# A change to a kernel

A Trainium2 kernel in raw Bass. Each change is traced through the code before it is run; then its result is given, and at the end why.

## The inputs

From the reference program:

~~~python
D_MODEL = 1024
BATCH = 1
SEQ = 512
DEPTH = 2
MEM_LEN = 256
D_POOL = D_MODEL // 2
POOL_WINDOWS = (2, 4, 8, 16)
N_POOL_GROUPS = len(POOL_WINDOWS)
POOL_GROUP_DIM = D_POOL // N_POOL_GROUPS
D_SG = D_MODEL // 2
N_SG_HEADS = 4
SG_HEAD_DIM = D_SG // N_SG_HEADS
CHUNK = 128
D_CONV = D_MODEL
CONV_WIDTH = 3
N_XHEADS = 4
XHEAD_DIM = D_MODEL // N_XHEADS
N_GROUPS = 4
EXPERTS_PER_GROUP = 8
N_EXPERTS = N_GROUPS * EXPERTS_PER_GROUP
TOP_K_INNER = 2
D_EXPERT = 512
DISPATCH_BLOCK = 128
N_EVEN = (DEPTH + 1) // 2
N_ODD = DEPTH // 2
ALPHA = (2.0 * DEPTH) ** 0.25
BETA = (8.0 * DEPTH) ** -0.25
LN_EPS = 1e-5
kernel_name = "hybrid_pool_sgate_shortconv_hmoe_deepnorm"
_drawn_inputs = setup_inputs
def setup_inputs(seed: int = 0) -> dict:
    key = jax.random.key(seed)
    ks = iter(jax.random.split(key, 40))
    f32 = jnp.float32
    D = D_MODEL
    def nrm(shape, scale):
        return jax.random.normal(next(ks), shape, f32) * scale
    d_in_even = D_POOL + 2 * D_SG
    return {
        "x": nrm((BATCH, SEQ, D), 1.0),
        "mem": nrm((BATCH, MEM_LEN, D), 1.0),
        "w_in_even": nrm((N_EVEN, D, d_in_even), D ** -0.5),
        "w_pool": nrm((N_EVEN, N_POOL_GROUPS, POOL_GROUP_DIM, POOL_GROUP_DIM), POOL_GROUP_DIM ** -0.5),
        "pool_scale": 1.0 + nrm((N_EVEN, D_POOL), 0.1),
        "ln_v_g": 1.0 + nrm((N_EVEN, D_SG), 0.02),
        "ln_v_b": nrm((N_EVEN, D_SG), 0.02),
        "w_spatial": nrm((N_EVEN, N_SG_HEADS, CHUNK, CHUNK), CHUNK ** -0.5),
        "b_spatial": 1.0 + nrm((N_EVEN, N_SG_HEADS, CHUNK), 0.1),
        "w_out_even": nrm((N_EVEN, D_POOL + D_SG, D), (D_POOL + D_SG) ** -0.5 * BETA),
        "w_in_odd": nrm((N_ODD, D, 3 * D_CONV), D ** -0.5),
        "conv_w": nrm((N_ODD, D_CONV, CONV_WIDTH), CONV_WIDTH ** -0.5),
        "conv_b": nrm((N_ODD, D_CONV), 0.02),
        "w_out_odd": nrm((N_ODD, D_CONV, D), D_CONV ** -0.5 * BETA),
        "wq_x": nrm((DEPTH, D, D), D ** -0.5),
        "wk_x": nrm((DEPTH, D, D), D ** -0.5),
        "wv_x": nrm((DEPTH, D, D), D ** -0.5 * BETA),
        "wo_x": nrm((DEPTH, D, D), D ** -0.5 * BETA),
        "ln_g": 1.0 + nrm((DEPTH, 3, D), 0.02),
        "ln_b": nrm((DEPTH, 3, D), 0.02),
        "wr_group": nrm((DEPTH, D, N_GROUPS), D ** -0.5),
        "br_group": nrm((DEPTH, N_GROUPS), 0.01),
        "wr_expert": nrm((DEPTH, N_GROUPS, D, EXPERTS_PER_GROUP), D ** -0.5),
        "br_expert": nrm((DEPTH, N_GROUPS, EXPERTS_PER_GROUP), 0.01),
        "w1": nrm((DEPTH, N_EXPERTS, D, D_EXPERT), D ** -0.5),
        "w3": nrm((DEPTH, N_EXPERTS, D, D_EXPERT), D ** -0.5),
        "w2": nrm((DEPTH, N_EXPERTS, D_EXPERT, D), D_EXPERT ** -0.5 * BETA),
    }
def setup_inputs(seed=0):
    import zlib
    import numpy as np
    out = dict(_drawn_inputs(seed))
    spreads = {}
    factors = {'ln_v_g': 24.374,
     'ln_v_b': 22.972,
     'conv_b': 5.206,
     'br_group': 47.615,
     'br_expert': 7.54,
     'b_spatial': 3.417}
    for name, (base, spread) in spreads.items():
        noise = np.random.default_rng([zlib.crc32(name.encode()), seed]).standard_normal(out[name].shape)
        drawn = base * np.exp(spread * noise) if base else spread * noise
        out[name] = __import__('jax').numpy.asarray(drawn.astype(out[name].dtype))
    for name, factor in factors.items():
        out[name] = (out[name] * factor).astype(out[name].dtype)
    return out
~~~

## The kernel

This version passes the check below. Parts that the changes do not touch are left out, as marked.

~~~python
from contextlib import ExitStack
import concourse.bass as bass
from concourse import mybir
F32, F32R, I32 = mybir.dt.float32, mybir.dt.float32r, mybir.dt.int32
ALU, ACT, AX = mybir.AluOpType, mybir.ActivationFunctionType, mybir.AxisListType
P = 128
D = 1024
KD = D // P
S = 512
TT = S // P
MEM = 256
MT = MEM // P
HALF = 512
SG_HEADS = 4
HEADS, HEAD_DIM = 4, 256
WINDOWS = (2, 4, 8, 16)
PAD = max(WINDOWS)
GROUPS, PER_GROUP = 4, 8
EXPERTS = GROUPS * PER_GROUP
# ... lines 20 to 25 left out
SLOTS = 64
PAIRS = EXPERTS // 2
MORE_BLOCKS = 2 * S // SLOTS
# ... lines 29 to 32 left out
RING = 6
RAW = 2
SPLIT_HALVES = 2
BANKS = 8
PAIR_TILES = 6
# ... lines 38 to 44 stand in the diff
def schedule():
    jobs, stream = {}, []
    count = [0]
    def job(*name):
        jobs[name] = count[0]
        count[0] += 1
        return jobs[name]
    def tile(kind, what, l, c, *last):
        stream.append((kind, (what, l, c), jobs.get(last)))
# ... lines 54 to 70 left out
    def xt_jobs(site, ts):
        for t in ts:
            for g in range(2):
                job("xt", site, t, g)
# ... lines 75 to 85 stand in the diff
            for g in range(4):
                job("pool_y", g)
# ... lines 88 to 129 left out
            v_tile(1, 0)
            first_pair(l, (2, 3))
# ... lines 132 to 142 stand in the diff
        for t in range(TT):
            for c in range(2):
                job("sum", l, t, c)
        if l + 1 < DEPTH:
            xt_jobs(3 * l + 3, range(TT))
    return jobs, stream
def place_tiles(jobs, stream):
    uses, release = [0] * RING, [None] * RING
    tile_slots, splits, moe_uses = {}, {}, {}
    raws = 0
    for kind, name, last in stream:
        if kind in ("split", "whole"):
            slot = raws % RAW
            raws += 1
            free = release[slot]
            if kind == "split":
                number = len(splits)
# ... lines 160 to 165 left out
        elif kind == "moe":
            l, j = name[1:]
            slot = TILE_SLOT[j]
            moe_uses.setdefault(l, {})[slot] = uses[slot]
            free = release[slot]
        elif kind == "ahead":
            tile_slots[name] = (None, None, ("filled", last))
            continue
# ... lines 174 to 180 stand in the diff
        tile_slots[name] = (slot, uses[slot], free)
    return tile_slots, splits, moe_uses
def count_highs():
    done, total = {}, 0
    for l in range(DEPTH):
        for step, n in ((("xt", 3 * l), 2 * TT), (("mix", l), TT if l else KD), (("mem", l), 0 if l else 1), (("xt", 3 * l + 1), 2 * TT), (("o", l), KD)):
# ... lines 187 to 189 left out
class Signals:
    def __init__(self, landed, filled, drained, gathered, silu, index_ready, stored, pool_step,
                 job0, slot_uses, ahead, runs, pair0, pairs):
        self.landed, self.filled, self.drained = landed, filled, drained
        self.gathered, self.silu, self.index_ready, self.stored = gathered, silu, index_ready, stored
        self.pool_step = pool_step
        self.ahead = ahead
        self.job0, self.slot_uses, self.pair0, self.pairs = job0, slot_uses, pair0, pairs
        self.rounds = pairs // 2
        self.runs = runs
# ... lines 200 to 204 left out
    def bank(self, j):
        return (self.job0 + j) % BANKS
    def wait_filled(self, eng, j, p, before=0):
        eng.wait_ge(self.filled[self.bank(j)], (self.job0 + j) // BANKS + 1 - before + p)
    def wait_drained(self, eng, j, p, before=0):
        eng.wait_ge(self.drained[self.bank(j)], (self.job0 + j) // BANKS + 1 - before + p)
def trunk(nc, x, mem, w_in_even, w_pool, pool_scale, ln_v_g, ln_v_b, w_spatial, b_spatial,
          w_out_even, w_in_odd, conv_w, conv_b, w_out_odd, wq_x, wk_x, wv_x, wo_x,
          ln_g, ln_b, wr_group, br_group, wr_expert, br_expert, w1, w3, w2, out):
    jobs, stream = schedule()
    tile_slots, splits, moe_uses = place_tiles(jobs, stream)
    highs_done = count_highs()
    with ExitStack() as ctx:
        def sb(name, shape, dt=F32):
            return ctx.enter_context(nc.sbuf_tensor(name, shape, dt))
        def sem(name):
            return ctx.enter_context(nc.semaphore(name))
# ... lines 222 to 229 left out
        area_x = sb("area_x", [P, 4096])
# ... lines 231 to 233 left out
        area_b = sb("area_b", [P, 4160])
# ... lines 235 to 239 left out
        x_hi, x_lo = parts("x_hi", area_x_at, KD, S), parts("x_lo", area_a_at, KD, S)
        o_hi, o_lo = parts("o_hi", area_a_at, KD, S), parts("o_lo", area_b_at, KD, S)
        area_kv = sb("area_kv", [P, 4096])
# ... lines 243 to 247 left out
        before = sb("before", [P, P])
# ... lines 249 to 263 left out
        iota_e = sb("iota_e", [P, EXPERTS])
        first_more = sb("first_more", [P, EXPERTS])
# ... lines 266 to 273 left out
        upper = sb("upper", [P, 1])
        gather_index = [sb(f"gather_index{u}", [P, 1], I32) for u in range(2)]
# ... lines 276 to 282 stand in the diff
        at = area_b[:, 0:4 * (PAD + S)].rearrange("p (g s) -> p g s", g=4)
        ut = area_b[:, 4 * (PAD + S):4 * (PAD + S) + 4 * S].rearrange("p (g s) -> p g s", g=4)
        cgt = work[:, :, :].rearrange("p a (m s) -> p (a m) s", m=2)
        zct = area_e[:, 0:4 * (S + 2)].rearrange("p (m s) -> p m s", m=4)
        pt = area_x[:, :].rearrange("p (h m s) -> p h m s", h=HEADS, m=MT)
        vn = area_kv[:, 0:2048].rearrange("p (t c) -> p t c", t=TT)
        dt_ = area_kv[:, 2048:4096].rearrange("p (g s) -> p g s", g=4)
        kt = area_kv[:, 0:2048].rearrange("p (n m) -> p n m", n=KD)
        va = area_kv[:, 2048:4096].rearrange("p (m d) -> p m d", m=MT)
        wpool = area_e[:, 0:512].rearrange("p (g d) -> p g d", g=4)
        wst = area_e[:, 512:1024].rearrange("p (h i) -> p h i", h=SG_HEADS)
        bsp = area_e[:, 1024:1536].rearrange("p (h i) -> p h i", h=SG_HEADS)
# ... lines 295 to 302 stand in the diff
        def small(n):
            used[0] += n
            assert used[0] <= 2 * D
            return flat[:, used[0] - n:used[0]]
# ... lines 307 to 312 left out
        oh = [small(TT * EXPERTS).rearrange("p (t e) -> p t e", t=TT) for _ in range(2)]
        chosen = small((TT + 1) * EXPERTS)
        ranks = small(TT * EXPERTS + EXPERTS)
        rank_i = small(TT * EXPERTS).bitcast(I32).rearrange("p (t e) -> p t e", t=TT)
        rank_hi = small(TT * EXPERTS).bitcast(I32).rearrange("p (t e) -> p t e", t=TT)
# ... lines 318 to 327 stand in the diff
        xg = [area_b[:, 0:1024], area_b[:, 2048:3072]]
        xgt = area_b[:, 1024:2048].rearrange("p (k s) -> p k s", k=KD)
# ... lines 330 to 339 left out
        landed = [sem(f"slot_landed{n}") for n in range(RING)]
        filled = [sem(f"bank_filled{n}") for n in range(BANKS)]
        drained = [sem(f"bank_drained{n}") for n in range(BANKS)]
        w_hi_set = sem("w_hi_set")
# ... lines 344 to 351 stand in the diff
        gb_landed = sem("gb_landed")
        router_landed = sem("router_landed")
# ... lines 354 to 360 stand in the diff
        rstd_ready = sem("rstd_ready")
        x_ready = sem("x_ready")
# ... lines 363 to 384 left out
        index_ready = [[sem(f"index_ready{u}{b}") for b in "ab"] for u in range(2)]
        stored = [[sem(f"stored{u}{b}") for b in "ab"] for u in range(2)]
# ... lines 387 to 393 stand in the diff
                                [sem(f"{m}_drained{n}") for n in range(BANKS)],
                                [sem(f"{m}_gathered{u}") for u in range(2)], sem(f"{m}_silu"),
                                [[sem(f"{m}_index{u}{b}") for b in "ab"] for u in range(2)],
                                [[sem(f"{m}_stored{u}{b}") for b in "ab"] for u in range(2)],
                                sem(f"{m}_step"), BANKS, [0] * RING, (0,) * PAIR_TILES, 0, PAIRS, MORE_PAIRS))
        def wait_filled(eng, *name):
            eng.wait_ge(filled[jobs[name] % BANKS], jobs[name] // BANKS + 1)
        def wait_drained(eng, *name):
            eng.wait_ge(drained[jobs[name] % BANKS], jobs[name] // BANKS + 1)
        def bank(*name):
            return ps[:, jobs[name] % BANKS, :]
        def is_drained(*name):
            return drained[jobs[name] % BANKS], 1
        def tile_view(slot, k):
            return ring[:, slot, 0:k * (KD * HALF // k)].rearrange("p (k n) -> p k n", k=k)
        split_chunks = KD // SPLIT_HALVES
        def split_number(what, l, c):
            return splits[what, l, c][0]
        def wait_pair_free(eng, number):
# ... lines 413 to 417 left out
        def _(sp):
# ... lines 419 to 422 left out
            source = {}
# ... lines 424 to 433 left out
            def wait_free(free):
                if free and free[0] == "filled":
                    sp.wait_ge(filled[free[1] % BANKS], free[1] // BANKS + 1)
                elif free:
                    sp.wait_ge(w_lo_set, SPLIT_HALVES * (free[1] + 1))
            def expert_rows(w, l, e, k):
                return w[l, bass.ds(e, 1)].rearrange("o (p k) n -> p (o k) n", k=k)
            def load_expert(l, sig, j, blocks):
                a, b = blocks
                w, e, k = ((w1, a, 8), (w3, a, 8), (w1, b, 8), (w3, b, 8), (w2, a, 4), (w2, b, 4))[j]
                slot = TILE_SLOT[j]
                sp.dma_start(tile_view(slot, k), expert_rows(w, l, e, k)).then_inc(sig.landed[slot], 16)
            def load_pair(l, sig, i, blocks, js=range(PAIR_TILES)):
                for j in js:
                    sig.wait_filled(sp, TILE_LAST[j], i, before=1)
                    load_expert(l, sig, j, blocks)
            def wait_stored(sig):
                for u in range(2):
                    for b in range(2):
                        sp.wait_ge(sig.stored[u][b], 16 * (sig.stored0 + sig.rounds))
            def load_outputs(l):
# ... lines 455 to 464 stand in the diff
                    slot, _, free = tile_slots[name]
                    wait_free(free)
                    sp.dma_start(tile_view(slot, KD), source[name]).then_inc(landed[slot], 16)
                    if name == ("cg", 1, 0):
                        load_outputs(0)
                elif kind == "moe":
                    wait_free(tile_slots[name][2])
# ... lines 472 to 480 stand in the diff
                    count = sp.value_load(more[0:1, 0:1], min_val=0, max_val=MORE_BLOCKS - 1)
                    with sp.If(count > 0):
                        with sp.Fori(0, MORE_PAIRS) as i:
                            a = sp.value_load(more[0:1, bass.ds(2 * i + 1, 1)], min_val=0, max_val=EXPERTS - 1)
                            b = sp.value_load(more[0:1, bass.ds(2 * i + 2, 1)], min_val=0, max_val=EXPERTS - 1)
                            load_pair(l, rest[l], i, (a, b))
                        for j in set(TILE_LAST):
                            rest[l].wait_filled(sp, j, MORE_PAIRS - 1)
# ... lines 489 to 491 left out
            for t in range(TT):
                sp.wait_ge(x_ready, TT * (3 * DEPTH - 1) + t + 1)
                sp.dma_start(out[0, t * P:(t + 1) * P, :], xs[:, t, :]).then_inc(out_stored, 16)
            sp.wait_ge(out_stored, 16 * TT)
        @block.tensor
        def _(pe):
# ... lines 498 to 505 left out
            def weights(what, l, c):
                slot, uses, _ = tile_slots[what, l, c]
                pe.wait_ge(landed[slot], 16 * uses)
                return tile_view(slot, KD)
            known = set()
            def split_product(dst, tile, x_known, operands, w_low_last=False):
                number = split_number(*tile)
                passes = ((0, 0), (1, 0), (0, 1)) if w_low_last else ((0, 0), (0, 1), (1, 0))
                for n, (x_low, w_low) in enumerate(passes):
                    if n == 0 or x_low:
                        x_known(x_low)
                    for k in range(KD):
                        if k % split_chunks == 0 and not x_low and (number, w_low, k) not in known:
                            known.add((number, w_low, k))
                            pe.wait_ge(w_lo_set if w_low else w_hi_set, SPLIT_HALVES * number + k // split_chunks + 1)
# ... lines 521 to 524 left out
            def columns(name, tile, m, x_known):
                turn = split_number(*tile) % 2
                dst, done = begin(*name)
                split_product(dst, tile, x_known, lambda k, x_low, w_low: (
                    (w_hi, w_lo)[w_low][turn][:, k, m * P:(m + 1) * P], (x_hi, x_lo)[x_low][:, k, :])).then_inc(done, 1)
            def rows(name, tile, parts_, t, x_known, w_low_last=False):
                turn = split_number(*tile) % 2
                dst, done = begin(*name)
                split_product(dst, tile, x_known, lambda k, x_low, w_low: (
                    parts_[x_low][:, k, t * P:(t + 1) * P], (w_hi, w_lo)[w_low][turn][:, k, :]), w_low_last)\
                    .then_inc(done, 1)
            def mem_known(low):
# ... lines 537 to 551 stand in the diff
            def transposes(name, pieces):
                dst, done = begin(*name)
                for q, piece in enumerate(pieces):
                    mm = pe.transpose(dst[:, q * P:(q + 1) * P], piece, ident[:, :])
                mm.then_inc(done, 1)
            def transpose_x(site, ts):
                for t in ts:
                    if site:
                        pe.wait_ge(x_ready, TT * (site - 1) + t + 1)
                    else:
                        pe.wait_ge(x_landed[t], 16)
                    for g in range(2):
                        transposes(("xt", site, t, g), [xs[:, t, (4 * g + q) * P:(4 * g + q + 1) * P] for q in range(4)])
            def wait_xt(site, ts=range(TT)):
                for t in ts:
                    for g in range(2):
                        wait_drained(pe, "xt", site, t, g)
# ... lines 569 to 575 left out
            def split_keys(c):
                turn = split_number("k", 0, c) % 2
# ... lines 578 to 597 left out
            def values(l, c):
                w = weights("v", l, c)
                for m in range(MT):
                    dst, done = begin("v", l, c, m)
                    for k in range(KD):
                        mm = pe.matmul(dst, memt[:, k, m * P:(m + 1) * P], w[:, k, :], start=(k == 0), stop=(k == KD - 1))
# ... lines 604 to 610 stand in the diff
                pe.wait_ge(tril_set, 1)
                transposes(("wst",), [wst[:, h, :] for h in range(SG_HEADS)])
# ... lines 613 to 628 left out
                def mixed(low, t, c):
                    if (t, c) != ROWS_ORDER[0]:
                        return
                    if not low:
                        pe.wait_ge(hi_set, highs_done["mix", 0])
# ... lines 634 to 638 left out
            def odd_mixer():
# ... lines 640 to 643 left out
                def mixed(low, t, c):
                    if c == 0:
                        if not low:
                            pe.wait_ge(hi_set, highs_done["xt", 3] + t + 1)
# ... lines 648 to 659 left out
            def attention(l):
# ... lines 661 to 686 left out
                def mixed(low, t, c):
                    if (t, c) != ROWS_ORDER[0]:
                        return
                    if not low:
                        pe.wait_ge(hi_set, highs_done["o", l])
# ... lines 692 to 695 left out
            def route(l, t):
# ... lines 697 to 719 left out
            def pair(sig, u, i):
                p = 2 * i + u
# ... lines 722 to 729 stand in the diff
                def bank_of(j):
                    sig.wait_drained(pe, j, p, before=1)
# ... lines 732 to 766 left out
            def experts(l):
# ... lines 768 to 775 left out
                with pe.If(count > 0):
                    for j in range(BANKS):
                        main[l].wait_drained(pe, j, PAIRS - 1)
# ... lines 779 to 786 left out
            def sums(l):
                pe.wait_ge(diag_set, l + 1)
                for t in range(TT):
                    for c in range(2):
                        dst, _ = begin("sum", l, t, c)
                        pe.matmul(dst, diag[:, 2 * TT, :], xs[:, t, c * HALF:(c + 1) * HALF], start=True, stop=False)
                for t in range(TT):
                    pe.wait_ge(y_landed[t], 16 * (l + 1))
                    for c in range(2):
                        n = jobs["sum", l, t, c] % BANKS
                        for e in range(2):
                            mm = pe.matmul(ps[:, n, :], diag[:, 2 * t + e, :],
# ... lines 799 to 805 stand in the diff
                else:
                    odd_mixer()
# ... lines 808 to 833 left out
        def _(act):
            def drain(name, dst, src, func=ACT.Copy, **how):
                wait_filled(act, *name)
# ... lines 837 to 844 stand in the diff
                             bank("xt", site, t, g).rearrange("p (q s) -> p q s", q=4))
            def copy_xt(site, ts):
                for t in ts:
                    for g in range(2):
                        name = ("xt", site, t, g)
                        drain(name, xt[:, 4 * g:4 * g + 4, t * P:(t + 1) * P],
                              bank(*name).rearrange("p (q s) -> p q s", q=4))
            def split_weights(what, l, c):
# ... lines 853 to 860 stand in the diff
                for j in range(2):
                    n = 4 * c + 2 * j
                    drain(("k", l, c, j), kt[:, n:n + 2, :], bank("k", l, c, j).rearrange("p (q m) -> p q m", q=2))
            def values(l, c):
# ... lines 865 to 871 stand in the diff
                split_weights("gate_u", 0, 0)
                for m in range(4):
                    drain(("pool_a", m), at[:, m, PAD:PAD + S], bank("pool_a", m))
                split_weights("mix", 0, 0)
                for m in range(4):
                    drain(("gate_u", m), ut[:, m, :], bank("gate_u", m), ACT.Gelu_apprx_tanh)
                drain(("wst",), wst[:, :, :], bank("wst").rearrange("p (h i) -> p h i", h=SG_HEADS))
# ... lines 879 to 886 left out
                for m in range(MT):
                    for g in range(2):
                        drain(("memt", m, g), memt[:, 4 * g:4 * g + 4, m * P:(m + 1) * P],
# ... lines 890 to 895 left out
            def odd_mixer():
                split_weights("z", 1, 0)
                for c in range(2):
                    for m in range(4):
                        if c:
                            wait_drained(act, "z", 0, m)
                        drain(("cg", c, m), cgt[:, m, :], bank("cg", c, m))
# ... lines 903 to 912 left out
            def attention(l):
                split_weights("q", l, 1)
                for m in range(4):
                    drain(("q", l, 0, m), qt[:, m, :], bank("q", l, 0, m))
                split_weights("wo", l, 0)
                for m in range(4):
                    drain(("q", l, 1, m), qt[:, 4 + m, :], bank("q", l, 1, m))
# ... lines 920 to 928 left out
                for j in range(8):
                    t, hp = j // 2, j % 2
                    drain(("pt", l, j), pt[:, 2 * hp:2 * hp + 2, :, t * P:(t + 1) * P],
# ... lines 932 to 952 left out
            def experts(l):
                with act.Fori(0, main[l].rounds) as i:
                    for u in range(2):
                        pair(main[l], u, i)
                act.wait_ge(more_known, l + 1)
                count = act.value_load(more[0:1, 0:1], min_val=0, max_val=MORE_BLOCKS - 1)
                with act.If(count > 0):
                    with act.Fori(0, rest[l].rounds) as i:
# ... lines 961 to 967 stand in the diff
                    split_weights("k", 0, 1)
                    keys(0, 0)
# ... lines 970 to 972 left out
                    values(0, 0)
# ... lines 974 to 979 stand in the diff
                copy_xt(3 * l + 2, range(3))
# ... lines 981 to 995 left out
        def _(dve):
# ... lines 997 to 999 left out
            def link(ins):
                steps[0] += 1
                ins.then_inc(dve_step, 1)
                dve.wait_ge(dve_step, steps[0])
            def measure(parts):
                turn = norms[0] % 2
# ... lines 1006 to 1009 left out
                dve.tensor_scalar(var_eps[turn][:, :], mean_var[turn][:, 1:2], LN_EPS, None, ALU.add).then_inc(var_ready, 1)
                norms[0] += 1
                return norms[0]
            def normalize(row, norm):
                turn = (norm - 1) % 2
# ... lines 1015 to 1017 left out
            def low(hi, lo, src):
                highs[0] += 1
                dve.wait_ge(hi_set, highs[0])
                return dve.tensor_tensor(lo, src, hi.bitcast(F32), ALU.subtract)
            def low_xt(site, t):
                for g in range(2):
                    cols = (slice(None), slice(4 * g, 4 * g + 4), slice(t * P, (t + 1) * P))
                    low(x_hi[cols], x_lo[cols], bank("xt", site, t, g).rearrange("p (q s) -> p q s", q=4))\
                        .then_inc(*is_drained("xt", site, t, g))
            def split_weights(what, l, c):
                number = split_number(what, l, c)
                slot, uses, _ = tile_slots[what, l, c]
                wait_pair_free(dve, number)
                for n in range(SPLIT_HALVES):
                    ks = slice(n * split_chunks, (n + 1) * split_chunks)
                    dve.wait_ge(w_hi_set, SPLIT_HALVES * number + n + 1)
                    dve.tensor_tensor(w_lo[number % 2][:, ks, :], tile_view(slot, KD)[:, ks, :],
                                      w_hi[number % 2][:, ks, :].bitcast(F32), ALU.subtract).then_inc(w_lo_set, 1)
            def layer_norm(site, residual, ahead=False, between=lambda t: None):
# ... lines 1037 to 1040 left out
                def end(t, begun):
                    pieces, norm = begun
                    turn = (norm - 1) % 2
                    if t == 0:
                        dve.wait_ge(gb_landed, 32 * (site + 1))
# ... lines 1046 to 1051 left out
                    for signal, value in read[t][len(pieces):]:
                        dve.wait_ge(signal, value)
                    dve.wait_ge(rstd_ready, norm)
                    dve.scalar_tensor_tensor(out=xs[:, t, :], in0=xs[:, t, :], scalar=rstd[turn][:, 0:1], in1=gb[:, 1, :],
                                             op0=ALU.mult, op1=ALU.add).then_inc(x_ready, 1)
# ... lines 1057 to 1067 left out
                dve.wait_ge(x_ready, TT * (site + 1))
# ... lines 1069 to 1092 left out
            def even_mixer():
# ... lines 1094 to 1098 left out
                for t in range(TT):
                    wait_drained(dve, "gate_v", t)
# ... lines 1101 to 1103 left out
                    dve.tensor_tensor(v, v, lnvb, ALU.add).then_inc(vn_ready, 1)
                split_weights("gate_u", 0, 0)
                for g, w in enumerate(WINDOWS):
                    wait_drained(dve, "pool_a", g)
                    src, span, turn = at[:, g, :], 1, 0
                    while span < w:
                        dst = work[:, turn, 0:PAD + S]
                        link(dve.tensor_tensor(dst[:, 2 * span - 1:], src[:, 2 * span - 1:], src[:, span - 1:PAD + S - span], ALU.add))
                        src, span, turn = dst, 2 * span, 1 - turn
# ... lines 1113 to 1115 left out
                    head = src[:, PAD:PAD + w - 1]
                    link(dve.tensor_tensor(head, head, inv_count[:, 0:w - 1], ALU.mult))
                    dve.tensor_tensor(dt_[:, g, 0:w - 1], head, a[:, 0:w - 1], ALU.subtract).then_inc(pooled, 1)
                    dve.wait_ge(pooled, g + 1)
                split_weights("mix", 0, 0)
                for g in range(4):
                    highs[0] += 1
                    dve.wait_ge(hi_set, highs[0])
# ... lines 1124 to 1126 left out
                def low_gated(h):
                    low(x_hi[:, 4 + h, :], x_lo[:, 4 + h, :], work[:, h % 2, 0:S]).then_inc(mixt_ready, 1)
                for h in range(SG_HEADS):
# ... lines 1130 to 1139 left out
                    dve.tensor_tensor(gate, gate, ut[:, h, :], ALU.mult).then_inc(gated, 1)
# ... lines 1141 to 1144 left out
                low(mem_hi[:, :, :], mem_lo[:, :, :], memt[:, :, :]).then_inc(mem_lo_set, 1)
            def odd_mixer():
                split_weights("z", 1, 0)
                link(dve.memset(zct[:, :, 0:2], 0.0))
                for c in range(2):
# ... lines 1150 to 1156 left out
                    for m in range(4):
# ... lines 1158 to 1165 left out
                        dve.tensor_tensor(conv, bank("bg", c, m), conv, ALU.mult).then_inc(*is_drained("bg", c, m))
# ... lines 1167 to 1169 left out
                for t in range(TT):
                    cols = (slice(None), slice(None), slice(t * P, (t + 1) * P))
                    low(x_hi[cols], x_lo[cols], mixt[cols]).then_inc(mixt_ready, 1)
                split_weights("mix", 1, 1)
            def attention(l):
                def find_max(j):
                    wait_filled(dve, "s", l, j)
                    link(dve.tensor_reduce(smax[:, j % 2, :], bank("s", l, j).rearrange("p (h m) -> p h m", h=2), AX.X, ALU.max))
                    dve.tensor_scalar(nsmax[:, j % 2, :], smax[:, j % 2, :], -SCALE, None, ALU.mult).then_inc(smax_ready, 1)
# ... lines 1179 to 1191 left out
                for n in range(8):
                    low(o_hi[:, n, :], o_lo[:, n, :], bank("o", l, n)).then_inc(*is_drained("o", l, n))
                split_weights("wo", l, 1)
            def first_of(cands, values, top, iota, least, onehot):
                shape = list(values.shape)
# ... lines 1197 to 1201 left out
            def take_logits(l, ts):
                for t in ts:
                    wait_filled(dve, "route", l, t)
                    dve.tensor_tensor(logits[:, t, :], bank("route", l, t)[:, 0:NROUTE], br[:, :], ALU.add)\
                       .then_inc(*is_drained("route", l, t))
            def router(l):
                take_logits(l, (2, 3))
                for t in range(TT):
                    wait_drained(dve, "route", l, t)
# ... lines 1211 to 1219 left out
                first_of(cand, lm, v0, iota_e[:, :], scr, oh[0])
                link(dve.scalar_tensor_tensor(out=lm, in0=oh[0], scalar=-3 * BIG, in1=lm, op0=ALU.mult, op1=ALU.add))
                link(dve.tensor_reduce(v1, lm, AX.X, ALU.max))
                first_of(cand, lm, v1, iota_e[:, :], scr, oh[1])
                link(dve.memset(chosen[:, TT * EXPERTS:], 0.0))
# ... lines 1225 to 1230 stand in the diff
                wait_drained(dve, "rank", l)
                rank_t = ranks[:, 0:TT * EXPERTS].rearrange("p (t e) -> p t e", t=TT)
                link(dve.tensor_copy(rank_i, rank_t))
                link(dve.tensor_scalar(extra_i, ranks[:, TT * EXPERTS:], float(SLOTS - 1), None, ALU.add))
                shift = SLOTS.bit_length() - 1
# ... lines 1236 to 1247 stand in the diff
                link(dve.tensor_tensor(slot, slot, rank_hi, ALU.add))
                link(dve.tensor_tensor(slot, slot, iota_e[:, :].unsqueeze(1).broadcast_to(rows), ALU.add))
                link(dve.scalar_tensor_tensor(out=slot, in0=rank_i, scalar=float(SLOTS), in1=slot, op0=ALU.mult, op1=ALU.add))
                for c in range(2):
                    link(dve.tensor_tensor(cand, oh[c], slot, ALU.mult))
# ... lines 1253 to 1256 left out
                half = [P, 2 * TT, SLOTS]
# ... lines 1258 to 1271 left out
                   .then_inc(rows_known, 1)
                dve.tensor_scalar(from_row[SLOTS:P, :], raw[SLOTS:P, 1:BLOCKS:2], 1, None, ALU.logical_shift_right)\
# ... lines 1274 to 1280 stand in the diff
                dve.wait_ge(gate_exp_ready, 2 * (l + 1))
                link(dve.tensor_reduce(gsum, exp_g, AX.X, ALU.add))
                link(dve.scalar_tensor_tensor(out=gsum, in0=dexp, scalar=1.0, in1=gsum, op0=ALU.add, op1=ALU.mult))
                link(dve.reciprocal(scr, gsum))
                link(dve.tensor_copy(gates[:, :, 0:1], scr.unsqueeze(2)))
# ... lines 1286 to 1289 left out
                dve.tensor_scalar(diag[:, 2 * TT, :], ident[:, :], ALPHA, None, ALU.mult).then_inc(diag_set, 1)
# ... lines 1291 to 1302 left out
            def experts(l):
                with dve.Fori(0, main[l].rounds) as i:
                    for u in range(2):
                        pair(main[l], u, i)
                dve.wait_ge(more_known, l + 1)
                count = dve.value_load(more[0:1, 0:1], min_val=0, max_val=MORE_BLOCKS - 1)
                with dve.If(count > 0):
# ... lines 1310 to 1318 stand in the diff
                if l == 0:
# ... lines 1320 to 1345 left out
        def _(pool):
            sets = [0]
            norms = [0]
            def link(ins):
                sets[0] += 1
                ins.then_inc(pool_set, 1)
                pool.wait_ge(pool_set, sets[0])
            def powers(n):
                for _ in range(n):
                    turn = norms[0] % 2
                    norms[0] += 1
                    pool.wait_ge(var_ready, norms[0])
                    pool.tensor_tensor(rstd[turn][:, :], var_eps[turn][:, :], minus_half[:, :], ALU.pow).then_inc(rstd_ready, 1)
            def load_gb(site):
                if site:
                    pool.wait_ge(x_ready, TT * site)
# ... lines 1362 to 1373 left out
                pool.dma_start(wr[:, :, 0:GROUPS], wr_group[l].rearrange("(k p) g -> p k g", p=P)).then_inc(router_landed, 16)
            def load_biases(l):
# ... lines 1376 to 1389 stand in the diff
                pool.wait_ge(rows_known, 3 * (l + 1))
                pool.wait_ge(x_stored, 16 * TT * (l + 1))
# ... lines 1392 to 1440 left out
            pool.affine_select(out=ident[:, :], in_=ident[:, :], compare_op=ALU.not_equal, fill=1.0, base=0,
                               pattern=[[-1, P]], channel_multiplier=1).then_inc(ident_set, 1)
            link(pool.memset(ones[:, :], 1.0))
            pool.affine_select(out=before[:, :], in_=ones[:, :], compare_op=ALU.is_gt, fill=0.0, base=0,
                               pattern=[[1, P]], channel_multiplier=-1).then_inc(ident_set, 1)
# ... lines 1446 to 1455 left out
            pool.affine_select(out=wst, in_=wst, compare_op=ALU.is_ge, fill=0.0, base=0,
                               pattern=[[0, SG_HEADS], [-1, P]], channel_multiplier=1).then_inc(tril_set, 1)
# ... lines 1458 to 1460 left out
            pool.iota(first_more[:, :], [[-1, EXPERTS]], base=EXPERTS - 1, channel_multiplier=0,
                      allow_small_or_imprecise_dtypes=True)
            pool.iota(number_a[:, :].rearrange("p (c t) -> p c t", c=2), [[1, 2], [2 * P, TT]], base=-INVALID,
                      channel_multiplier=2, allow_small_or_imprecise_dtypes=True)
# ... lines 1465 to 1472 left out
            for l in range(DEPTH):
                powers(TT)
# ... lines 1475 to 1481 stand in the diff
                    load_biases(l + 1)
                experts(l)
# ... lines 1484 to 1504 left out
~~~

## The check

Each version is built for the chip and then run in the instruction-level simulator with its race detector on. The run must end, and the outputs must be finite and agree with the reference within bounds. A version can fail by a data race, a semaphore race, a deadlock, NaN or inf, wrong values, a read of memory that it has not written, or a refusal by the build. The simulator fills memory that was never written with NaN and refuses most reads of bytes that still belong to an earlier tile.

## Change 1, to the kernel above

~~~diff
--- before.py
+++ after.py
@@ -38,7 +38,7 @@
 XG0, XG1, HA, HB, TA, YA, TB, YB = range(8)
 TILE_LAST = (HA, HA, HB, HB, YA, YB)
 TILE_SLOT = (4, 5, 2, 3, 1, 0)
-AHEAD = (1, 0, 0, 0, 0, 0)
+AHEAD = ((1, 0, 0, 0, 0, 0), (1, 1, 0, 0, 0, 0))
 ROWS_ORDER = ((0, 0), (1, 0), (0, 1), (1, 1), (2, 0), (3, 0), (2, 1), (3, 1))
 WO_ORDER = ((0, 0), (1, 0), (0, 1), (1, 1), (2, 0), (2, 1), (3, 0), (3, 1))
 ROUTE_FIRST, ROUTE_AT = (0, 1), (3, 0)
@@ -75,11 +75,12 @@
     def first_pair(l, js):
         for j in js:
             tile("moe", "moe", l, j)
-    xt_jobs(0, range(TT))
     for l in range(DEPTH):
         if l == 0:
             for what in ("gate_v", "pool_a", "gate_u"):
                 for m in range(4):
+                    if what == "gate_v":
+                        xt_jobs(0, [m])
                     job(what, m)
                 tile("split", what, l, 0, what, 3)
             job("wst")
@@ -132,11 +133,12 @@
         job("table", l)
         if l == 0:
             v_tile(1, 1)
-            tile("ahead", "ahead", l, None, "route", l, TT - 1)
+            tile("ahead", "ahead", l, 0, "route", l, TT - 1)
             first_pair(l, (4, 5))
         else:
             first_pair(l, (4, 5, 0, 1, 2, 3))
-            tile("ahead", "ahead", l, None, "route", l, TT - 1)
+            tile("ahead", "ahead", l, 1, "o", l, KD - 1)
+            tile("ahead", "ahead", l, 0, "route", l, TT - 1)
         jobs["moe", l] = count[0]
         tile("pairs", "moe", l, None)
         count[0] += BANKS * PAIRS
@@ -174,7 +176,7 @@
         else:
             l = name[1]
             for j, slot in enumerate(TILE_SLOT):
-                uses[slot] += PAIRS - 1 - AHEAD[j]
+                uses[slot] += PAIRS - 1 - AHEAD[l][j]
                 release[slot] = ("filled", jobs["moe", l] + BANKS * (PAIRS - 1) + TILE_LAST[j])
             continue
         uses[slot] += 1
@@ -276,7 +278,7 @@
         store_index = [[sb(f"store_index{u}{b}", [P, 1], I32) for b in "ab"] for u in range(2)]
         more = sb("more", [P, 1 + MORE_BLOCKS], I32)
         ps = ctx.enter_context(nc.psum_tensor("ps", [P, BANKS, HALF], F32))
-        tile_ahead = area_x[:, :].rearrange("p (k n) -> p k n", k=KD)
+        tile_ahead = [area[:, :].rearrange("p (k n) -> p k n", k=KD) for area in (area_x, area_kv)]
         xt = area_x[:, :].rearrange("p (k s) -> p k s", k=KD)
         mixt = area_b[:, 0:4096].rearrange("p (k s) -> p k s", k=KD)
         qt = mixt
@@ -295,8 +297,6 @@
         lnvg, lnvb = area_e[:, 1536:2048], area_e[:, 2048:2560]
         mem_rows = gb
         memt = area_e[:, 0:2048].rearrange("p (k m) -> p k m", k=KD)
-        upto = area_b[:, 1024:2048].rearrange("p (a b) -> p a b", a=EXPERTS)
-        upto_x = area_b[:, 2048:3072].rearrange("p (a b) -> p a b", a=EXPERTS)
         more_x = area_b[:, 3072:3072 + MORE_BLOCKS * EXPERTS].rearrange("p (a b) -> p a b", a=MORE_BLOCKS)
         flat = work[:, :, :].rearrange("p a b -> p (a b)")
         used = [0]
@@ -318,10 +318,11 @@
         slot = small(TT * EXPERTS).rearrange("p (t e) -> p t e", t=TT)
         gmax, gmin, v0, v1, gsum, dexp, scr = (small(TT) for _ in range(7))
         extra_i = small(EXPERTS).bitcast(I32)
-        extra, upto_n, base_n = small(EXPERTS), small(EXPERTS), small(EXPERTS)
+        scan = [small(EXPERTS // 2 + EXPERTS) for _ in range(2)]
+        upto_n, below_n = (scan[1][:, EXPERTS // 2 - n:EXPERTS // 2 - n + EXPERTS] for n in range(2))
+        base_n = small(EXPERTS)
         place_n = small(2 * TT)
         more_n = small(MORE_BLOCKS)
-        iota_b = small(MORE_BLOCKS)
         diag = flat[:, 0:(2 * TT + 1) * P].rearrange("p (n s) -> p n s", n=2 * TT + 1)
         at_slot = area_a[:, 0:2 * TT * P].rearrange("p (n s) -> p n s", n=2 * TT)
         at_block = area_a[:, 2 * TT * P:2 * TT * (P + BLOCKS)].rearrange("p (n b) -> p n b", n=2 * TT)
@@ -344,8 +345,9 @@
         w_lo_set = sem("w_lo_set")
         hi_set = sem("hi_set")
         mem_landed = sem("mem_landed")
+        half_landed = sem("half_landed")
         mem_lo_set = sem("mem_lo_set")
-        ahead_landed = sem("ahead_landed")
+        ahead_landed = [sem(f"ahead_landed{j}") for j in range(2)]
         x_landed = [sem(f"x_landed{n}") for n in range(TT)]
         even_landed = sem("even_landed")
         rows_landed = sem("rows_landed")
@@ -354,7 +356,6 @@
         ident_set = sem("ident_set")
         pool_set = sem("pool_set")
         consts_set = sem("consts_set")
-        mask_set = sem("mask_set")
         tril_set = sem("tril_set")
         dve_step = sem("dve_step")
         var_ready = sem("var_ready")
@@ -387,7 +388,7 @@
         main, rest = [], []
         for l in range(DEPTH):
             main.append(Signals(landed, filled, drained, gathered, silu_done, index_ready, stored, pool_step,
-                                jobs["moe", l], moe_uses[l], AHEAD, l, 0, PAIRS))
+                                jobs["moe", l], moe_uses[l], AHEAD[l], l, 0, PAIRS))
             m = f"more{l}"
             rest.append(Signals([sem(f"{m}_landed{n}") for n in range(RING)],
                                 [sem(f"{m}_filled{n}") for n in range(BANKS)],
@@ -455,10 +456,18 @@
                 wait_stored(main[l])
                 for t in range(TT):
                     sp.dma_start(y_pair[t], y_dram[l].rearrange("(t p r) n -> t p (r n)", p=P, r=4)[t]).then_inc(y_landed[t], 16)
-            for t in range(TT):
+            def load_x(t):
                 sp.dma_start(xs[:, t, :], x[0, t * P:(t + 1) * P, :]).then_inc(x_landed[t], 16)
             for n, (kind, name, _) in enumerate(stream):
                 l = name[1]
+                if n == 0:
+                    load_x(0)
+                    for half, signal in enumerate((half_landed, landed[tile_slots[name][0]])):
+                        ks = slice(half * split_chunks, (half + 1) * split_chunks)
+                        sp.dma_start(tile_view(tile_slots[name][0], KD)[:, ks, :], source[name][:, ks, :]).then_inc(signal, 16)
+                    for t in range(1, TT):
+                        load_x(t)
+                    continue
                 if n == 2:
                     sp.dma_start(mem_rows[:, :, :], mem[0].rearrange("(m p) d -> p m d", p=P)).then_inc(mem_landed, 16)
                 if kind in ("split", "whole"):
@@ -472,9 +481,10 @@
                     load_expert(l, main[l], name[2], (0, 1))
                 elif kind == "ahead":
                     wait_free(tile_slots[name][2])
-                    sp.dma_start(tile_ahead, expert_rows(w1, l, 2, 8)).then_inc(ahead_landed, 16)
+                    j = name[2]
+                    sp.dma_start(tile_ahead[j], expert_rows((w1, w3)[j], l, 2, 8)).then_inc(ahead_landed[j], 16)
                 else:
-                    load_pair(l, main[l], 1, (2, 3), [j for j in range(PAIR_TILES) if not AHEAD[j]])
+                    load_pair(l, main[l], 1, (2, 3), [j for j in range(PAIR_TILES) if not AHEAD[l][j]])
                     with sp.Fori(2, PAIRS) as i:
                         load_pair(l, main[l], i, (2 * i, 2 * i + 1))
                     sp.wait_ge(more_known, l + 1)
@@ -537,15 +547,15 @@
                 if ("mem", low) not in known:
                     known.add(("mem", low))
                     pe.wait_ge(mem_lo_set if low else hi_set, 1 if low else highs_done["mem", 0])
-            def xt_known(site):
+            def xt_known(site, ts=range(TT)):
                 def wait(low):
-                    if (site, low) in known:
+                    if (site, low, ts[-1]) in known:
                         return
-                    known.add((site, low))
+                    known.add((site, low, ts[-1]))
                     if not low:
-                        pe.wait_ge(hi_set, highs_done["xt", site])
+                        pe.wait_ge(hi_set, highs_done["xt", site] - 2 * (TT - 1 - ts[-1]))
                     else:
-                        for t in range(TT):
+                        for t in ts:
                             for g in range(2):
                                 wait_drained(pe, "xt", site, t, g)
                 return wait
@@ -604,7 +614,8 @@
                     mm.then_inc(done, 1)
             def even_mixer():
                 for t in range(TT):
-                    rows(("gate_v", t), ("gate_v", 0, 0), (x_hi, x_lo), t, xt_known(0), w_low_last=True)
+                    transpose_x(0, [t])
+                    rows(("gate_v", t), ("gate_v", 0, 0), (x_hi, x_lo), t, xt_known(0, [t]), w_low_last=True)
                 for what in ("pool_a", "gate_u"):
                     for m in range(4):
                         columns((what, m), (what, 0, 0), m, xt_known(0))
@@ -722,8 +733,8 @@
                 def tile(j, k):
                     slot = TILE_SLOT[j]
                     if sig.ahead[j] and isinstance(i, int) and u == 1:
-                        pe.wait_ge(ahead_landed, 16 * (sig.runs + 1))
-                        return tile_ahead
+                        pe.wait_ge(ahead_landed[j], 16 if j else 16 * (sig.runs + 1))
+                        return tile_ahead[j]
                     apart = 0 if isinstance(i, int) else sig.ahead[j]
                     pe.wait_ge(sig.landed[slot], 16 * (sig.slot_uses[slot] + 1 - apart + p))
                     return tile_view(slot, k)
@@ -799,7 +810,6 @@
                                            y_pair[t][:, e * D + c * HALF:e * D + (c + 1) * HALF], start=False, stop=(e == 1))
                         mm.then_inc(filled[n], 1)
             pe.wait_ge(ident_set, 2)
-            transpose_x(0, range(TT))
             for l in range(DEPTH):
                 if l == 0:
                     even_mixer()
@@ -837,8 +847,8 @@
                 act.activation(dst, src, func, **how).then_inc(*is_drained(*name))
             def high(dst, src, func=ACT.Copy, **how):
                 act.activation(dst, src, func, **how).then_inc(hi_set, 1)
-            def high_xt(site):
-                for t in range(TT):
+            def high_xt(site, ts=range(TT)):
+                for t in ts:
                     for g in range(2):
                         wait_filled(act, "xt", site, t, g)
                         high(x_hi[:, 4 * g:4 * g + 4, t * P:(t + 1) * P],
@@ -853,8 +863,11 @@
                 number = split_number(what, l, c)
                 slot, uses, _ = tile_slots[what, l, c]
                 wait_pair_free(act, number)
-                act.wait_ge(landed[slot], 16 * uses)
                 for n in range(SPLIT_HALVES):
+                    if number == 0 and n == 0:
+                        act.wait_ge(half_landed, 16)
+                    else:
+                        act.wait_ge(landed[slot], 16 * uses)
                     ks = slice(n * split_chunks, (n + 1) * split_chunks)
                     act.activation(w_hi[number % 2][:, ks, :], tile_view(slot, KD)[:, ks, :], ACT.Copy).then_inc(w_hi_set, 1)
             def keys(l, c):
@@ -865,7 +878,9 @@
                 for m in range(MT):
                     drain(("v", l, c, m), va[:, m, c * HALF:(c + 1) * HALF], bank("v", l, c, m))
             def even_mixer():
+                high_xt(0, [0])
                 split_weights("gate_v", 0, 0)
+                high_xt(0, range(1, TT))
                 split_weights("pool_a", 0, 0)
                 for t in range(TT):
                     drain(("gate_v", t), vn[:, t, :], bank("gate_v", t), ACT.Gelu_apprx_tanh)
@@ -961,7 +976,6 @@
                         for u in range(2):
                             pair(rest[l], u, i)
             for l in range(DEPTH):
-                high_xt(3 * l)
                 if l == 0:
                     even_mixer()
                     split_weights("k", 0, 0)
@@ -974,6 +988,7 @@
                     split_weights("q", 0, 0)
                     values(0, 1)
                 else:
+                    high_xt(3)
                     odd_mixer()
                 high_xt(3 * l + 1)
                 attention(l)
@@ -1225,6 +1240,8 @@
                 dve.tensor_tensor(chosen[:, 0:TT * EXPERTS].rearrange("p (t e) -> p t e", t=TT), oh[0], oh[1], ALU.add)\
                    .then_inc(chosen_ready, 1)
                 dve.tensor_tensor(dexp, v1, v0, ALU.subtract).then_inc(gate_in_ready, 1)
+                for n in range(2):
+                    link(dve.memset(scan[n][:, 0:EXPERTS // 2], 0.0))
                 dve.memset(xg[0], 0.0).then_inc(xg_cleared, 1)
                 wait_filled(dve, "rank", l)
                 dve.tensor_copy(ranks, bank("rank", l)[:, 0:(TT + 1) * EXPERTS]).then_inc(*is_drained("rank", l))
@@ -1236,12 +1253,13 @@
                 link(dve.tensor_scalar(rank_hi, rank_i, shift, None, ALU.logical_shift_right))
                 link(dve.tensor_scalar(rank_i, rank_i, SLOTS - 1, None, ALU.bitwise_and))
                 link(dve.tensor_scalar(extra_i, extra_i, shift, None, ALU.logical_shift_right))
-                link(dve.tensor_scalar(extra, extra_i, -1.0, 0.0, ALU.add, ALU.max))
-                dve.wait_ge(mask_set, 2 * (l + 1))
-                link(dve.tensor_tensor(upto_x, upto, extra.unsqueeze(1).broadcast_to([P, EXPERTS, EXPERTS]), ALU.mult))
-                link(dve.tensor_reduce(upto_n, upto_x, AX.X, ALU.add))
-                link(dve.tensor_tensor(base_n, upto_n, extra, ALU.subtract))
-                link(dve.tensor_tensor(base_n, base_n, first_more[:, :], ALU.add))
+                head, span, turn = EXPERTS // 2, 1, 0
+                link(dve.tensor_scalar(scan[0][:, head:], extra_i, -1.0, 0.0, ALU.add, ALU.max))
+                while span < EXPERTS:
+                    src, dst = scan[turn], scan[1 - turn]
+                    link(dve.tensor_tensor(dst[:, head:], src[:, head:], src[:, head - span:head - span + EXPERTS], ALU.add))
+                    span, turn = 2 * span, 1 - turn
+                link(dve.tensor_tensor(base_n, below_n, first_more[:, :], ALU.add))
                 rows = [P, TT, EXPERTS]
                 link(dve.scalar_tensor_tensor(out=slot, in0=rank_hi, scalar=0.0, in1=base_n.unsqueeze(1).broadcast_to(rows),
                                               op0=ALU.is_gt, op1=ALU.mult))
@@ -1274,7 +1292,7 @@
                    .then_inc(rows_known, 1)
                 dve.tensor_scalar(to_row[:, :], raw[:, :], 2.0, upper[:, 0:1], ALU.mult, ALU.add).then_inc(rows_known, 1)
                 shape = [P, MORE_BLOCKS, EXPERTS]
-                link(dve.tensor_tensor(more_x, upto_n.unsqueeze(1).broadcast_to(shape), iota_b.unsqueeze(2).broadcast_to(shape), ALU.is_le))
+                link(dve.tensor_tensor(more_x, upto_n.unsqueeze(1).broadcast_to(shape), iota_e[:, 0:MORE_BLOCKS].unsqueeze(2).broadcast_to(shape), ALU.is_le))
                 link(dve.tensor_reduce(more_n, more_x, AX.X, ALU.add))
                 link(dve.tensor_copy(more[:, 0:1], upto_n[:, EXPERTS - 1:EXPERTS]))
                 dve.tensor_scalar(more[:, 1:], more_n, float(EXPERTS - 1), None, ALU.min).then_inc(more_known, 1)
@@ -1310,9 +1328,10 @@
                     with dve.Fori(0, rest[l].rounds) as i:
                         for u in range(2):
                             pair(rest[l], u, i)
-            for t in range(TT):
+            low_xt(0, 0)
+            split_weights("gate_v", 0, 0)
+            for t in range(1, TT):
                 low_xt(0, t)
-            split_weights("gate_v", 0, 0)
             split_weights("pool_a", 0, 0)
             for l in range(DEPTH):
                 dve.wait_ge(consts_set, 1)
@@ -1376,14 +1395,6 @@
                 pool.dma_start(br[:, 0:GROUPS], br_group[l:l + 1, :].partition_broadcast(P)).then_inc(rows_landed, 16)
                 pool.dma_start(br[:, GROUPS:], br_expert[l:l + 1].rearrange("o g e -> o (g e)").partition_broadcast(P))\
                     .then_inc(rows_landed, 16)
-            def masks(l):
-                wait_filled(pool, "wo", l, TT - 1, 1)
-                link(pool.memset(upto, 1.0))
-                pool.affine_select(out=upto, in_=upto, compare_op=ALU.is_ge, fill=0.0, base=0,
-                                   pattern=[[1, EXPERTS], [-1, EXPERTS]], channel_multiplier=0).then_inc(mask_set, 1)
-                pool.wait_ge(x_ready, TT * (3 * l + 2))
-                pool.iota(iota_b, [[1, MORE_BLOCKS]], base=0, channel_multiplier=0,
-                          allow_small_or_imprecise_dtypes=True).then_inc(mask_set, 1)
             def dispatch(l):
                 for t in range(TT):
                     pool.dma_start(x_dram[l][t * P:(t + 1) * P, :], xs[:, t, :]).then_inc(x_stored, 16)
@@ -1475,7 +1486,6 @@
                 load_gb(3 * l + 1)
                 powers(TT)
                 load_gb(3 * l + 2)
-                masks(l)
                 dispatch(l)
                 if l + 1 < DEPTH:
                     load_router(l + 1)
~~~

### Trace

1. The hunks, in diff order.
- `AHEAD` becomes one tuple per layer; layer 1 also takes j=1 (slot 5) ahead.
- `schedule`: the site-0 `xt` jobs move between the `gate_v` jobs, which changes job numbers and so PSUM banks.
- Two `ahead` entries for layer 1, named 0 and 1; the second is freed by `("o", l, KD - 1)`.
- `place_tiles`: the use count takes `AHEAD[l][j]`.
- `tile_ahead` is a list over `area_x` and `area_kv`.
- `upto`, `upto_x`, `extra`, `iota_b` and `mask_set` go; `scan`, `below_n` and `half_landed` come; `ahead_landed` becomes a list.
- SP: x tile 0, then two half loads of the first tile, then x tiles 1 to 3.
- PE: `xt_known` per row tile; transposes interleaved with `gate_v`.
- ACT: `high_xt` split around `split_weights("gate_v")`, with a half-wise wait.
- DVE: zeroing of `scan`, a prefix scan, `iota_e` for `iota_b`, and a new prologue order.
- Pool: `masks` is removed.

2. `AHEAD`. For l=1, j=1, slot 5 receives pair 0, then pairs 2 to 15: one load counted at the `moe` entry and PAIRS-2 = 14 counted by `uses[slot] += PAIRS - 1 - AHEAD[l][j]`. PE at p=0 waits `slot_uses + 1`; at p=1 it takes `tile_ahead[1]`; at p=2, `apart` = 1 gives `slot_uses + 2`, the second load; at p=15 it gives `slot_uses + 15`, the last. The counts agree. `ahead_landed[1]` gets 16 once, and the wait is 16; `ahead_landed[0]` reaches 32 in layer 1 and the wait is `16 * (1 + 1)`.

3. Can the DMA into `area_kv` overwrite live `kt` or `va`? SP waits on `filled` for the last `o` job of layer 1. The Trainium skill's TensorE page states that matmuls start and complete in program order, so the `o` products before it, and the earlier `s` products, have read their operands. `y_pair`'s definition is left out, but its printed loads follow `wait_stored(main[l])`, after the experts. No conflict shows in the printed lines.

4. The first tile. Could `landed` at 16 be taken for both halves? The DMA page says two DMAs do not finish in issue order. ACT waits `half_landed` for n=0 and `landed` for n=1, and DVE follows `w_hi_set`, one count per half. Each half is read only after its own DMA, so this closes.

5. The job numbers. The loop calls `xt_jobs(0, [m])` and then `job("gate_v", m)`, counting from 0; each `xt_jobs` call makes two jobs:
- t=0: xt 0 and 1, gate_v 2.
- t=1: xt 3 and 4, gate_v 5.
- t=2: xt 6 and 7, gate_v 8.
- t=3: xt 9 and 10, gate_v 11.
Banks are the number modulo 8. Job 8 takes bank 0 after `xt 0,0,0`; job 9 takes bank 1 after `xt 0,0,1`; job 10, `("xt", 0, 3, 1)`, takes bank 2 after job 2, `("gate_v", 0)`. Previously xt held 0 to 7 and the first `gate_v` reused bank 0, whose earlier holder was a transpose.

6. PE runs `transpose_x(0, [t])` and then `rows(("gate_v", t), ...)`, the same order as the numbers. For t=0 it needs `w_hi`, `w_lo`, `x_hi` and `x_lo`. ACT supplies `high_xt(0, [0])` and the weight highs; DVE supplies `low_xt(0, 0)` and the weight lows. `xt_known` asks for `highs_done["xt", 0] - 6`, that is 8 - 6 = 2, which are the two highs of t=0. So `gate_v 0` is produced and `filled[2]` becomes 1. The first trip closes.

7. The middle trips. ACT goes on with `high_xt(0, range(1, TT))`: t=1 (jobs 3 and 4, banks 3 and 4) and t=2 (jobs 6 and 7, banks 6 and 7). All are first uses. `gate_v 1` takes bank 5. Job 8 needs bank 0 drained by `low_xt(0, 0)`, which is done. These pass.

8. The last trip. Job 9 needs bank 1 drained by `low_xt(0, 0)`, done. Job 10 needs bank 2 drained of `gate_v 0`. Who drains it? Only ACT: `drain(("gate_v", t), vn[:, t, :], bank("gate_v", t), ACT.Gelu_apprx_tanh)`. In ACT's printed `even_mixer` that follows `high_xt(0, range(1, TT))` and `split_weights("pool_a", 0, 0)`. Inside `high_xt`, the last trip is `wait_filled(act, "xt", 0, 3, 1)`, that is `filled[2] >= 2`. PE's transpose for job 10 raises that to 2.

9. The circle: ACT waits for job 10 before it can drain job 2; PE must have job 2's bank drained before it writes job 10. Could DVE break it? `low_xt(0, 3)` needs ACT's high of t=3, and DVE's `even_mixer` only waits on `gate_v` being drained. The Trainium skill gives ScalarE's queue as strict FIFO, so ACT cannot take the drain early.

10. The body of `begin` is left out. The filled/drained pair with its per-bank counts serves exactly this reuse. If `begin` held no wait, job 10 would overwrite `gate_v 0` before it was read: ACT reads it strictly after seeing job 10 filled, so the bank would hold a transpose. Either way the version cannot be right; with the bank handshake the result is a certain stall on every schedule.

11. The scan. Spans 1, 2, 4, 8, 16 move turn 0→1→0→1→0→1, ending in `scan[1]`. At span 16 the source starts at column 0, inside the 16 zeroed columns. `below_n` begins at column 15, a zero, so it is the exclusive sum that `upto_n - extra` gave. Source and destination are different buffers, and each step is linked. MORE_BLOCKS is 16, so `iota_e[:, 0:16]` has enough entries. The `small` total includes left-out lines and cannot be formed.

12. Removing `masks` removes its `x_ready` wait at `TT * (3 * l + 2)` ahead of `dispatch`, which reads `xs`. `load_gb(3 * l + 2)` just before waits `TT * site`, the same value. The printed wait on `mask_set` goes too. This closes.

13. Weighing: the only fault found is met first, in layer 0's fourth row tile. ACT waits at `filled[2] >= 2`, PE waits at `drained[2] >= 1`, and DVE waits behind ACT. The forecast is a deadlock over PSUM bank 2, with the unseen wait in `begin` as the one assumption.

Verdict before the run: it deadlocks (chance of passing: 3 in 100).

### Result

The version read memory that it had not written, or went out of bounds.

~~~text
RuntimeError: Attempt to read data for sbuf tensor w_hi0_49 (id: 11) accessed memory that's uninitialized
~~~

## Trying a fix

The message says that `w_hi0_49` is read before it is written, so the stall of steps 8 and 9 had not yet been reached. `xt_known(0, [0])` adds `(site, low, ts[-1])`, that is (0, 0, 0), to `known`. `split_product` then finds its weight key `(number, w_low, k)`, also (0, 0, 0), present and skips the `w_hi_set` wait, so PE reads `w_hi[0]` unguarded. With low = 1 the key (0, 1, 0) likewise drops a `w_lo_set` wait. The change lengthened the old two-part key. The repair needs distinct keys; a tag matches the `("mem", low)` style. The circle of steps 8 and 9 would probably show next: ACT must drain `gate_v` 0 before it waits for job 10, which leaves job numbers in PE order.

~~~diff
--- before.py
+++ after.py
@@ -550,7 +550,7 @@
             def xt_known(site, ts=range(TT)):
                 def wait(low):
-                    if (site, low, ts[-1]) in known:
+                    if ("xt", site, low, ts[-1]) in known:
                         return
-                    known.add((site, low, ts[-1]))
+                    known.add(("xt", site, low, ts[-1]))
                     if not low:
                         pe.wait_ge(hi_set, highs_done["xt", site] - 2 * (TT - 1 - ts[-1]))
@@ -881,7 +881,9 @@
                 high_xt(0, [0])
                 split_weights("gate_v", 0, 0)
-                high_xt(0, range(1, TT))
+                high_xt(0, range(1, TT - 1))
+                drain(("gate_v", 0), vn[:, 0, :], bank("gate_v", 0), ACT.Gelu_apprx_tanh)
+                high_xt(0, [TT - 1])
                 split_weights("pool_a", 0, 0)
-                for t in range(TT):
+                for t in range(1, TT):
                     drain(("gate_v", t), vn[:, t, :], bank("gate_v", t), ACT.Gelu_apprx_tanh)
                 split_weights("gate_u", 0, 0)
~~~

Tagged keys cannot equal weight keys, so both weight waits return. ACT now does not need job 10 before raising `drained[2]` to 1; PE can then write job 10, and DVE raises the count to 2 afterwards. Later reuses of banks 5, 0 and 3 wait for drains that ACT reaches without them. No buffer or count is added. The remaining risk is a fault hidden behind the early stop, in the second ahead tile, the scan or left-out lines. Chance of passing: 85 in 100.

The patched version passed the check.

The run confirms the tagged keys with the drain hunk; the patched version was not run on a chip. The patch cures the fault. The tagged keys were not tested without the drain hunk, so the stall, which rests on the left-out body of `begin`, is not proven. ACT's highs of the last row tile now follow the drain of `gate_v` 0. Numbering all site-0 `xt` jobs first, in `schedule`, with PE's transposes moved ahead of the `gate_v` products to match, is another way to mend the stall, but it would leave the equal keys.

## Why change 1 failed

One set, `known`, suppresses repeated waits of more than one kind, so a key of one kind must never equal a key of another. The rule comes from the code. Before the change the pair `(site, low)` could not equal a three-part weight key, and that protected the waits. A chip would be exposed too: the Trainium skill's architecture page says engines synchronize only through semaphores. Chip not run.

The trace in hindsight. Step 6 went wrong. It said that PE "needs `w_hi`, `w_lo`, `x_hi` and `x_lo`" and closed with "The first trip closes", assuming that the weight waits were emitted. It named who supplies them but never ran `known` by hand for the first row tile.

Step 4 covered ACT's and DVE's reads of the halves, not PE's reads of `w_hi`. Step 13 said that the stall in the fourth row tile is met first; that is false, since the unwritten read comes in the first row tile. Its forecast and the verdict, a deadlock, therefore named the wrong failure.

The stall of steps 8 and 9 was not run: the version stopped before it. It is likely real, given a bank wait in `begin`. The patched version does not have it: its second hunk drains `gate_v` 0 before `high_xt(0, [TT - 1])`.

To carry over. When a change lengthens or alters a key in a set that suppresses repeated waits, list the keys that every writer adds, zeros included, and check that none equals another kind of key.
